# A change to a kernel

A Trainium2 kernel in raw Bass. Each change is traced through the code before it is run; then its result is given, and at the end why.

## The inputs

From the reference program:

~~~python
D_MODEL = 1024
BATCH = 1
SEQ = 512
DEPTH = 1
DEC_BATCH = 8
DEC_SEQ = 16
PAST_LEN = 512
CHUNK = 64
N_MEM = 256
EPS = 1e-6
GDN_HEADS = 4
GDN_DK = 128
GDN_DV = 128
GDN_CONV = 4
GDN_QK = GDN_HEADS * GDN_DK
GDN_V = GDN_HEADS * GDN_DV
GDN_CONV_DIM = 2 * GDN_QK + GDN_V
SC_DIM = 256
SC_GROUPS = 4
SC_CONV = 3
SB_HEADS = 4
SB_DH = 64
SB_W = SB_HEADS * SB_DH
SB_BLOCK = 128
D_MIX = GDN_V + SC_DIM + SB_W
IN_SIZES = (GDN_QK, GDN_QK, GDN_V, GDN_V, GDN_HEADS, GDN_HEADS,
            SC_DIM, SC_DIM, SC_DIM, SB_W, SB_W, SB_W)
D_IN = 2 * GDN_QK + 2 * GDN_V + 2 * GDN_HEADS + 3 * SC_DIM + 3 * SB_W
MEM_HEADS = 4
MEM_DH = 128
MEM_W = MEM_HEADS * MEM_DH
D_FF = 2816
FFN_CONV = 3
kernel_name = "hybrid_streaming_encoder_step"
F32 = jnp.float32
~~~

The reference program's inputs, by name, type and shape:

~~~text
x_prompt: float32 [1, 512, 1024]
x_sample: float32 [8, 16, 1024]
mem_prompt: float32 [1, 256, 1024]
state_gdn: float32 [1, 8, 4, 128, 128]
cache_gdn_conv: float32 [1, 8, 3, 1536]
cache_sc_conv: float32 [1, 8, 2, 256]
cache_sb_k: float32 [1, 8, 512, 4, 64]
cache_sb_v: float32 [1, 8, 512, 4, 64]
cache_mem_k: float32 [1, 8, 256, 4, 128]
cache_mem_v: float32 [1, 8, 256, 4, 128]
cache_ffn_conv: float32 [1, 8, 2, 2816]
norm_mix_g: float32 [1, 1024]
w_in: float32 [1, 1024, 3592]
gdn_conv_w: float32 [1, 4, 1536]
gdn_A_log: float32 [1, 4]
gdn_dt_bias: float32 [1, 4]
gdn_norm_g: float32 [1, 128]
sc_conv_w: float32 [1, 3, 256]
sc_norm_g: float32 [1, 256]
sb_norm_g: float32 [1, 256]
w_mix_out: float32 [1, 1024, 1024]
norm_mem_g: float32 [1, 1024]
mem_in_norm_g: float32 [1, 1024]
w_mq: float32 [1, 1024, 512]
w_mk: float32 [1, 1024, 512]
w_mv: float32 [1, 1024, 512]
mq_norm_g: float32 [1, 128]
mk_norm_g: float32 [1, 128]
w_mo: float32 [1, 512, 1024]
norm_ffn_g: float32 [1, 1024]
w_gate: float32 [1, 1024, 2816]
w_up: float32 [1, 1024, 2816]
ffn_conv_w: float32 [1, 3, 2816]
w_down: float32 [1, 2816, 1024]
~~~

## The kernel

This version passes the check below. Parts that the changes do not touch are left out, as marked.

~~~python
import concourse.bass as bass
from concourse import mybir
from contextlib import ExitStack
import math
F32 = mybir.dt.float32
F32R = mybir.dt.float32r
ALU = mybir.AluOpType
ACT = mybir.ActivationFunctionType
AX = mybir.AxisListType
P = 128
D_MODEL, SEQ, DEC_BATCH, DEC_SEQ, PAST_LEN = 1024, 512, 8, 16, 512
KD = D_MODEL // P
TOK = SEQ + DEC_BATCH * DEC_SEQ
PT = SEQ // P
NT = TOK // P
HALF = TOK // 2
# ... lines 17 to 22 left out
FT = D_FF // P
# ... lines 24 to 26 left out
PAD = 3
RMAX = 14.0
RING = 6
BLK = 2048
LEVELS = 7
# ... lines 32 to 44 left out
ARENA = 16512
R0 = ARENA
R1 = R0 + NT * D_MODEL * 4
R2 = R1 + 2 * KD * TOK * 4
RF = R2 + 5 * BLK * 4
R3 = R2 + 6 * BLK * 4
CQ = R3 + 16 * TOK * 4
KT = CQ + 2 * TOK * 4
YB = KT + 2 * TOK * 4
TILE = 2048
# ... lines 55 to 61 stand in the diff
    ctx = ExitStack()
    with ctx:
        at_r5 = [R5]
        def at(name, shape, offset, dt=F32):
            return nc.alloc_sbuf_tensor_at(name, shape, dt, offset=offset)
        def keep(name, shape, dt=F32):
# ... lines 68 to 70 left out
            t = at(name, shape, at_r5[0], dt)
# ... lines 72 to 77 left out
        xres = at("xres", [P, NT, D_MODEL], R0)
# ... lines 79 to 85 left out
        hhi = at("hhi", [P, KD, TOK], R1, F32R)
        hlo = at("hlo", [P, KD, TOK], R1 + KD * TOK * 4, F32R)
# ... lines 88 to 120 left out
        wraw = [at(f"wraw{n}", [P, BLK], R2 + BLK * 4 * n) for n in range(3)]
# ... lines 122 to 139 left out
        gmem = at("gmem", [P, D_MODEL], R3 + 30720)
        xn2 = [at(f"xn2{n}", [P, D_MODEL], R3 + 34816 + 4096 * n) for n in range(2)]
        junk2 = at("junk2", [P, D_MODEL], R3 + 43008)
        gffn = at("gffn", [P, D_MODEL], R3 + 47104)
        probs = [at(f"probs{n}", [P, HEADS, N_MEM], R3 + 30720 + 4096 * n) for n in range(2)]
        probT = [at(f"probT{n}", [P, HEADS, 2, P], R3 + 38912 + 4096 * n) for n in range(2)]
        qz = [at(f"qz{n}", [P, HEADS, P], (EARLY + 12288, R5 + 11520)[n]) for n in range(2)]
        oms = at("oms", [P, HEADS, P], R3 + 30720)
        mkout = at("mkout", [P, 2, 512], R3 + 51200)
        pz = [at(f"pz{n}", [P, HEADS, 2, P], RF + 2 * TILE * n) for n in range(2)]
# ... lines 150 to 163 stand in the diff
        scC = at("scC", [P, 2, TOK], at_r5[0] - 2 * TOK * 4)
        w8pad = at("w8pad", [P, KD, 32], MEMV)
        memkT = keep("memkT", [P, HEADS, N_MEM])
        assert at_r5[0] == MEMV
        memv = keep("memv", [P, 2, 512])
        at_cb = at_r5[0]
        cb = [keep(f"cb{n}", [P, 672]) for n in range(2)]
        LTb = [at(f"LTb{n}", [P, HEADS, BLOCK], at_cb + BT * n) for n in range(NT)]
        smp_v, smp_kb, smp_kd = [at(f"smp_{n}", [P, HEADS, P], o) for n, o in
                                 (("v", at_cb), ("kb", at_cb + 2688), ("kd", RF + 3 * TILE))]
        xn3 = [at(f"xn3{n}", [P, D_MODEL], at_r5[0] - 2 * 2688 - 4096 * (2 - n)) for n in range(2)]
        junk3 = at("junk3", [P, D_MODEL], at_r5[0] - 2 * 2688)
        ident = keep("ident", [P, P])
        ones = keep("ones", [P, P])
        uptri = keep("uptri", [P, P])
        up16 = keep("up16", [P, P])
        same16 = keep("same16", [P, P])
# ... lines 181 to 187 stand in the diff
        newm = keep("newm", [P, 224])
        newi = keep("newi", [P, 224])
        own8 = keep("own8", [P, DEC_BATCH])
# ... lines 191 to 221 left out
        fcw = flanes[:, 0:FT * 3].rearrange("p (a b) -> p a b", b=3)
        cacheF = flanes[:, FT * 3:FT * 19].rearrange("p (a b) -> p a b", b=16)
        fcst = at("fcst", [P, FT, 18], R5 + 1696)
        assert at_r5[0] <= 229344, at_r5[0]
        bank = [ctx.enter_context(nc.psum_tensor(f"bank{b}", [P, 512], F32)) for b in range(8)]
        bank_full = [sem(f"bank_full{b}") for b in range(8)]
        bank_free = [sem(f"bank_free{b}") for b in range(8)]
        w_loaded = [sem(f"w_loaded{n}") for n in range(3)]
        s = {n: sem(n) for n in (
# ... lines 231 to 233 left out
            "l2_ready", "ratio_act", "ratio_ready", "decay_row", "decay_src", "beta_src", "gates", "gates_act", "dif_ready", "dt_ready", "dtu_ready", "small_exp",
            "lt_ready", "xt0_ready", "xb_ready", "xt_zero", "lb_ready", "lm_ready", "kd_ready", *[f"v_cache_loaded{n}" for n in range(DEC_BATCH)],
            *[f"k_cache_loaded{n}" for n in range(DEC_BATCH)], "yb_ready", "apart_zero", "apart_ready", "A_ready", "q_blocks", "past_ready", "st_loaded", "vm_ready", "sqf_ready", "rf_ready", "y_ready",
# ... lines 237 to 243 stand in the diff
            return bank[b][:, :].rearrange("p (a b) -> p a b", a=4)
        def conv_s(t):
            return t[:, PAD + SEQ:PAD + SEQ + DEC_BATCH * (PAD + DEC_SEQ)].rearrange("p (b t) -> p b t", b=DEC_BATCH)
        def apart(t, n):
            return t.rearrange("p a (b c t) -> p a b c t", b=DEC_BATCH // 2, c=2)[:, :, :, n, :]
        def act_slots(n):
            j = n % (FIRST + KD)
            return (first_hi[:, j, :], first_lo[:, j, :]) if j < FIRST else (hhi[:, j - FIRST, :], hlo[:, j - FIRST, :])
# ... lines 252 to 264 left out
        use = {}
# ... lines 266 to 270 left out
        def filled(eng, key):
            b, n = use[key]
            eng.wait_ge(bank_full[b], n)
            return b
        def evacuated(eng, key):
            b, n = use[key]
            eng.wait_ge(bank_free[b], n)
# ... lines 278 to 286 left out
        def passed(eng, key):
            kind, what = ends[key]
            if kind == "bank":
                filled(eng, what)
            else:
                eng.wait_ge(s["kstep"], what)
        def quarter(t, c, k):
# ... lines 294 to 301 stand in the diff
            return len(blocks) - 1
        def rows(w, k0, nk, c0):
            blocks.append((w[k0 * P:(k0 + nk) * P, c0:c0 + 512].rearrange("(k p) c -> p k c", p=P), nk, 512))
# ... lines 305 to 313 left out
        B_MQ = [cols(A["w_mq"], 256 * n) for n in range(2)]
        B_MV = [rows(A["w_mv"], k, 4, 0) for k in (0, 4)]
        B_MO = [[rows(A["w_mo"], 0, 4, 512 * h)] for h in range(2)]
# ... lines 317 to 323 stand in the diff
                return whi_gate[:, :].rearrange("p (k c) -> p k c", k=nk)
            return t[i % len(t)][:, 0:nk * n].rearrange("p (k c) -> p k c", k=nk)
        NI = 20
        SB_ITEMS = [("p", h, i) for i in range(PT) for h in (0, 1)] + [("s", p, None) for p in range(4)] \
# ... lines 328 to 331 left out
        UNITS = [(name, i, c, h) for name, i in [("sC", B_SC), ("sx", B_SX)] + [(("qkv", n), b) for n, b in enumerate(B_QKV)]
# ... lines 333 to 344 left out
        def _(pe):
# ... lines 346 to 355 left out
            def done(ins, key):
                ins.then_inc(bank_full[use[key][0]], 1)
# ... lines 358 to 361 left out
            def across(name, i, hi, lo, cs=(0, 1), ready=lambda c, k: None):
                lo_cut(pe, i)
                wh, wl = wv(whi, i), wv(wlo, i)
                for c in cs:
                    keys = [(name, c, h) for h in range(2)]
                    bs = [take(k) for k in keys]
                    for k in range(KD):
                        ready(c, k)
                        for w, parts in ((wh, (hi, lo)), (wl, (hi,))):
                            for h in range(2):
                                for a in parts:
                                    ins = T.matmul(bank[bs[h]][:, 0:HALF], w[:, k, c * P:(c + 1) * P],
                                                   a[:, k, h * HALF:(h + 1) * HALF],
                                                   start=(k == 0 and w is wh and a is hi),
                                                   stop=(k == KD - 1 and w is wl))
                                if k == KD - 1 and w is wl:
                                    done(ins, keys[h])
                ends[i] = ("bank", keys[1])
# ... lines 380 to 410 left out
            def down(name, half, blks, left, tiles, ready=None, behind=lambda i: None, cut=lo_cut):
# ... lines 412 to 415 left out
                for i in blks:
                    cut(pe, i)
                    wh, wl = wv(whi, i), wv(wlo, i)
                    for kk in range(blocks[i][1]):
                        if ready:
                            ready(half, k)
                        hi, lo = left(half, k)
# ... lines 423 to 436 left out
            def rows_tiles(name, half, blks, left, ts):
# ... lines 438 to 440 left out
                for i in blks:
# ... lines 442 to 444 left out
                    for b, t in zip(bs, ts):
                        tt = slice(t * P, (t + 1) * P)
                        for kk in range(blocks[i][1]):
                            hi, lo = left(half, k + kk)
# ... lines 449 to 467 left out
            def scores(n):
                kind, x, i = SB_ITEMS[n]
# ... lines 470 to 480 left out
                for b2 in range(2):
                    bt = 2 * x + b2
                    pe.wait_ge(s[f"k_cache_loaded{bt}"], 16)
                    for hp in range(2):
                        g = 2 * b2 + hp
                        r = slice(32 * g, 32 * g + 32)
                        last = T.matmul(bank[zo][r, :], qbl[:, hp, bt, :], kTs[bt][:, hp, :], start=True, stop=True)
                        if g == 3:
                            done(last, ("z", n, 0))
                        last = T.matmul(bank[zn][r, 0:P], qbl[:, hp, bt, :], kT[:, hp, SEQ:TOK], start=True, stop=True)
                        if g == 3:
                            done(last, ("z", n, 1))
            def turn_probs(n):
                kind, x, i = SB_ITEMS[n]
                pe.wait_ge(s["A_ready"], n + 1)
                nb = i + 1 if kind == "p" else 5
                lo = 640 - nb * P
# ... lines 498 to 521 left out
            def values(n):
                kind, x, i = SB_ITEMS[n]
# ... lines 524 to 578 left out
            across(("cq", 0), B_CQ, hhi, hlo, ready=lambda c, k: pe.wait_ge(s["hlo_ready"], k + 1) if c == 0 else None)
# ... lines 580 to 977 left out
                    rows_tiles("mo", half, B_MO[half], lambda h, k: (omhi[:, k, :], omlo[:, k, :]), (n,))
# ... lines 979 to 1007 left out
            across_half(("gate", 0), B_GU[0][0], 0)
            turn_norm3(4)
            across_half(("up", 0), B_GU[0][1], 0)
            for n in range(3, NT):
                for g in range(2):
# ... lines 1013 to 1020 stand in the diff
                    o = bank[take(key)][:, 0:HALF]
                    for k in range(half_block):
                        T.matmul(o, w[0][:, k, :], a[0][:, k, :], start=(k == 0), stop=False)
                        T.matmul(o, w[0][:, k, :], a[1][:, k, :], start=False, stop=False)
                        ins = T.matmul(o, w[1][:, k, :], a[0][:, k, :], start=False, stop=(k == half_block - 1))
                    done(ins, key)
# ... lines 1027 to 1039 stand in the diff
                product((name, "p5"), t_part(0), s_part(0))
# ... lines 1041 to 1054 stand in the diff
                return act_slots(FT * h + k)
            down("dn", 0, B_DN[0], left_a, NT, ready_a)
            down("dn", 1, B_DN[1], left_a, NT, ready_a)
        @block.sync
        def _(sp):
            D = sp.dma_start
            def load_w(i):
                if i >= 3:
                    passed(sp, i - 3)
                D(wv(wraw, i), blocks[i][0]).then_inc(w_loaded[i % 3], 16)
            D(gains[:, :, :], A["gains"]).then_inc(s["gains_loaded"], 16)
            D(wv(wraw, 0)[:, 0:2, :], blocks[0][0][:, 0:2, :]).then_inc(s["w_first"], 16)
            for p in range(X_PARTS):
                if p == 1:
                    D(wv(wraw, 0)[:, 2:4, :], blocks[0][0][:, 2:4, :]).then_inc(w_loaded[0], 16)
                D(xT[:, 2 * p:2 * p + 2, :], A["xT"][:, 2 * p:2 * p + 2, :]).then_inc(s[f"x_loaded{p}"], 16)
            load_w(1)
            D(lanes[:, :], A["lanes"]).then_inc(s["small_loaded"], 16)
            load_w(2)
            D(mrow[0][:, :], A["mem_prompt"][0:P, :]).then_inc(s["mrow_loaded"], 16)
            D(mrow[1][:, :], A["mem_prompt"][P:2 * P, :]).then_inc(s["mrow_loaded"], 16)
            def load_mem_k(bt):
                D(kmT[bt][:, :, :], A["cache_mem_k"][bt]).then_inc(s[f"k_cache_loaded{bt}"], 16)
            def load_k(bt):
                D(kTs[bt][:, :, :], A["cache_sb_k"][bt]).then_inc(s[f"k_cache_loaded{bt}"], 16)
            def load_v(bt):
                D(vraw[bt][:, :, :], A["cache_sb_v"][bt].rearrange("(j p) c -> p j c", p=P)).then_inc(s[f"v_cache_loaded{bt}"], 16)
            for i in range(3, B_OUT[0][0]):
# ... lines 1083 to 1103 left out
                if i == B_QKV[1]:
                    for t in range(NT):
                        evacuated(sp, ("ck", 0, t))
                    for col, name in ((0, "sb_k"), (256, "sb_v")):
                        D(O["p_" + name].rearrange("(t p) c -> p t c", p=P), ckv[:, 0:PT, col:col + 256])\
                            .then_inc(s["out_sb"], 16)
                        D(O["s_" + name], ckv[:, PT, col:col + 256]).then_inc(s["out_sb"], 16)
            sp.wait_ge(s["conv_done"], 14)
            D(O["gdn_conv"], cst[:, :, :]).then_inc(s["out_rows"], 16)
            D(O["sc_conv"], scst[:, :, :]).then_inc(s["out_rows"], 16)
# ... lines 1114 to 1116 left out
            for bt in range(DEC_BATCH):
                D(stS[:, bt, :, :], A["state_gdn"][bt].rearrange("h k v -> k h v")).then_inc(s["st_loaded"], 16)
# ... lines 1119 to 1121 left out
            D(xres[:, 0:PT, :], A["x_prompt"].rearrange("(t p) c -> p t c", p=P)).then_inc(s["xres_loaded"], 16)
            D(xres[:, PT, :], A["x_sample"]).then_inc(s["xres_loaded"], 16)
            D(O["p_gdn_state"].rearrange("h k v -> k h v"), stP[(PT - 1) % 2][:, :, :]).then_inc(s["out_pstate"], 16)
# ... lines 1125 to 1127 left out
            for bt in range(DEC_BATCH):
                D(O["s_gdn_state"][bt].rearrange("h k v -> k h v"), stS[:, bt, :, :]).then_inc(s["out_sstate"], 16)
            D(memT[:, :, :], A["memT"]).then_inc(s["memT_loaded"], 16)
            load_mem_k(2)
            load_w(B_OUT[1][1])
            sp.wait_ge(s["ylo_ready"], 8)
            D(gmem[:, :], A["norm_mem_g"].partition_broadcast(P)).then_inc(s["gm_loaded"], 16)
            D(flanes[:, :], A["flanes"]).then_inc(s["f_loaded"], 16)
            for bt in (3, 4):
                load_mem_k(bt)
            for i in range(B_MK[0], B_MO[0][0] + 1):
                load_w(i)
                if i == B_MQ[1]:
                    D(gffn[:, :], A["norm_ffn_g"].partition_broadcast(P)).then_inc(s["gm_loaded"], 16)
                    for t in range(2):
                        evacuated(sp, ("mk", 0, t))
                    D(O["p_mem_k"].rearrange("(t p) c -> p t c", p=P), mkout[:, :, :]).then_inc(s["out_mk"], 16)
# ... lines 1145 to 1153 left out
            passed(sp, B_MV[1])
# ... lines 1155 to 1158 left out
            for t in range(2):
                evacuated(sp, ("mv", 0, t))
            D(O["p_mem_v"].rearrange("(t p) c -> p t c", p=P), memv[:, :, :]).then_inc(s["out_mv"], 16)
            load_w(B_GU[0][0])
# ... lines 1163 to 1168 stand in the diff
            for i in range(B_DN[0][0] + 2, NB):
                load_w(i)
            for half in range(2):
                for t in range(NT):
                    evacuated(sp, ("dn", half, t))
                    c = slice(512 * half, 512 * half + 512)
                    dst = O["y_prompt"][t * P:(t + 1) * P, c] if t < PT else O["y_sample"][:, c]
                    D(dst, xres[:, t, c]).then_inc(s["out_y"], 16)
            for name, n in (("out_sb", 4), ("out_mk", 1), ("out_mv", 1), ("out_rows", 2), ("out_frows", 1),
                            ("out_pstate", 1), ("out_sstate", DEC_BATCH), ("out_y", 2 * NT)):
                sp.wait_ge(s[name], 16 * n)
        @block.gpsimd
        def _(pool):
            G = nc.gpsimd
            chain = [0]
            def link(ins):
                chain[0] += 1
                ins.then_inc(s["pool_chain"], 1)
                pool.wait_ge(s["pool_chain"], chain[0])
            sel = G.affine_select
            upper, lower = half64(0), half64(1)
            G.memset(epsc[:, :], EPS).then_inc(s["eps_ready"], 1)
            G.memset(ones[:, :], 1.0).then_inc(s["ones_ready"], 1)
# ... lines 1192 to 1194 left out
            def cut_lo(i):
                pool.wait_ge(s["w_hi_ready"], i + 1)
                G.tensor_tensor(wv(wlo, i), wv(wraw, i), wv(whi, i).bitcast(F32), ALU.subtract)\
                    .then_inc(s["w_lo_ready"], 1)
# ... lines 1199 to 1202 left out
            G.tensor_tensor(add4[:, :], add4[:, :], ident[:, 96:104], ALU.add).then_inc(s["add4_ready"], 1)
            pool.wait_ge(s["small_loaded"], 16)
            G.tensor_copy(w8pad[:, :, 0:8], w8raw[:, :, :]).then_inc(s["w8_ready"], 1)
# ... lines 1206 to 1236 left out
            for l in range(LEVELS):
                up = lmask[:, l + 1, :] if l < LEVELS - 1 else uptri[:, :]
# ... lines 1239 to 1247 left out
            G.tensor_scalar(newi[:, :], newm[:, :], -1.0, 1.0, ALU.mult, ALU.add).then_inc(s["consts"], 1)
# ... lines 1249 to 1296 left out
            G.memset(apart_q[:, :, :, :], 0.0).then_inc(s["apart_zero"], 1)
# ... lines 1298 to 1305 left out
            for n, f in enumerate(GN):
# ... lines 1307 to 1309 left out
                G.tensor_tensor(mxlo[:, f, :], mixed(f), mxhi[:, f, :].bitcast(F32), ALU.subtract)\
                    .then_inc(s["ylo_ready"], 1)
            passed(pool, B_MV[1])
            for n in range(2):
                ins = G.memset(pz[n][:, :, :, :], 0.0)
            ins.then_inc(s["pz_ready"], 1)
            for n in range(3):
                for g in range(2):
                    evacuated(pool, ("norm3", n, g))
# ... lines 1319 to 1324 stand in the diff
            e = act_e
            chain = [0]
            def link(ins):
                chain[0] += 1
                ins.then_inc(s["act_chain"], 1)
                e.wait_ge(s["act_chain"], chain[0])
            def cut_hi(i):
                e.wait_ge(w_loaded[i % 3], 16 * (i // 3 + 1))
                if i == B_GU[0][0]:
# ... lines 1334 to 1344 stand in the diff
            def hi_part(kind, n, dst):
                for g in range(2):
                    b = filled(e, (kind, n, g))
                    V(dst[:, 4 * g:4 * g + 4], quad(b), ACT.Copy).then_inc(s["h_hi_ready"], 1)
# ... lines 1349 to 1352 left out
            def token_hi(p):
                e.wait_ge(s[f"x_loaded{p}"], 16)
                for k in (2 * p, 2 * p + 1):
                    V(xhi[:, k, :], xT[:, k, :], ACT.Copy, scale=gains[:, 0, k:k + 1]).then_inc(s["xhi_ready"], 1)
# ... lines 1357 to 1361 left out
            e.wait_ge(w_loaded[0], 16)
            V(whi[0][:, BLK // 2:BLK], wraw[0][:, BLK // 2:BLK], ACT.Copy).then_inc(s["w_hi_ready"], 1)
# ... lines 1364 to 1378 left out
            for k in range(KD):
                e.wait_ge(s["hf_ready"], k + 1)
                V(hhi[:, k, :], xT[:, k, :], ACT.Copy).then_inc(s["hhi_ready"], 1)
            b = filled(e, ("rcol", 0))
            V(rcol[:, :], bank[b][:, 0:8 * NT].rearrange("p (t e) -> p t e", e=8)[:, :, 0], ACT.Copy).then_inc(bank_free[b], 1)
            evacuated(e, ("rcol", 0))
            for t in range(NT):
                b = filled(e, ("ck", 0, t))
                V(ckv[:, t, :], bank[b][:, :], ACT.Copy, scale=rcol[:, t:t + 1]).then_inc(bank_free[b], 1)
# ... lines 1388 to 1393 left out
            def gate(ct):
                e.wait_ge(s["conv_done"], ct + 3)
                V(cb[ct % 2][:, PAD:PAD + TOK], qkvz[:, ct, :], ACT.Sigmoid).then_inc(s["sig_ready"], 1)
            def conv_half(ct, key, h):
                t = cb[ct % 2]
                b = filled(e, key)
                if h == 0:
                    V(t[:, PAD:PAD + HALF], bank[b][:, 0:HALF], ACT.Copy).then_inc(bank_free[b], 1)
                    return
                V(t[:, PAD + HALF:PAD + SEQ], bank[b][:, 0:SEQ - HALF], ACT.Copy)
                V(conv_s(t)[:, :, PAD:], bank[b][:, SEQ - HALF:HALF].rearrange("p (b t) -> p b t", b=DEC_BATCH),
                  ACT.Copy).then_inc(bank_free[b], 1)
            def to_conv(ct, keys):
                conv_half(ct, keys[0], 0)
                conv_half(ct, keys[1], 1)
# ... lines 1409 to 1414 left out
            def sb_in(n):
                kind, x, i = SB_ITEMS[n]
# ... lines 1417 to 1428 left out
            def sb_turned(n):
                nb = SB_ITEMS[n][2] + 1 if SB_ITEMS[n][0] == "p" else 5
                for g in range(at_banks(n)):
                    b = filled(e, ("AT", n, g))
                    w = min(4, nb - 4 * g) * P
                    V(att_t[n % DEEP][:, 512 * g:512 * g + w], bank[b][:, 0:w], ACT.Copy).then_inc(bank_free[b], 1)
            def to_sbuf_half(dst, key, h):
                b = filled(e, key)
                V(dst[:, h * HALF:(h + 1) * HALF], bank[b][:, 0:HALF], ACT.Copy).then_inc(bank_free[b], 1)
# ... lines 1438 to 1446 left out
            def keys_out():
                for hp in range(2):
                    for g, (c0, w) in enumerate(((0, SEQ), (SEQ, P))):
                        b = filled(e, ("kT", hp, g))
                        V(kT[:, hp, c0:c0 + w], bank[b][:, 0:w], ACT.Copy).then_inc(bank_free[b], 1)
            def to_yc(hp):
                b = filled(e, ("oc", hp))
                V(yc[:, hp, 0:SEQ], bank[b][:, :], ACT.Copy).then_inc(bank_free[b], 1)
# ... lines 1455 to 1462 left out
            def values_out(n):
# ... lines 1464 to 1467 left out
                V(ovs[x % 2][:, :], bank[b][:, 0:P], ACT.Copy).then_inc(bank_free[b], 1)
# ... lines 1469 to 1563 left out
            for l in range(1, LEVELS - 1):
                for i in TILES_AT[l]:
                    b = filled(e, ("Y", l, i))
                    V(Xb[i][:, :, :], packed(b), ACT.Copy).then_inc(bank_free[b], 1)
# ... lines 1568 to 1570 left out
            for i in range(PT):
                b = filled(e, ("X", LEVELS - 2, i))
                V(Xb[i][upper, :, :], packed(b)[upper, :, :], ACT.Copy).then_inc(bank_free[b], 1)
            for i in range(PT):
                b = filled(e, ("Y", LEVELS - 1, i))
                V(Xb[i][lower, :, :], packed(b)[lower, :, :], ACT.Copy, scale=-1.0).then_inc(bank_free[b], 1)
# ... lines 1577 to 1588 left out
            def vn_part(i):
                b = filled(e, ("vn", i))
                V((smp_vn if i == PT else scr[8 + i % 2])[:, :, :], quad(b), ACT.Copy).then_inc(bank_free[b], 1)
            def o_part(i):
                b = filled(e, ("o", i) if i < PT else ("oT", 0))
                V(qkvz[:, 0:HEADS, i * P:(i + 1) * P], quad(b), ACT.Copy).then_inc(bank_free[b], 1)
# ... lines 1595 to 1603 left out
            def y_hi(n):
                e.wait_ge(s["y_ready"], n + 1)
                V(mxhi[:, GN[n], :], mixed(GN[n]), ACT.Copy).then_inc(s["yhi_ready"], 1)
# ... lines 1607 to 1609 left out
            for i in range(PT):
# ... lines 1611 to 1617 left out
                elif i == 1:
                    b = filled(e, ("o", PT))
                    V(smp_o[:, :, :], quad(b), ACT.Copy).then_inc(bank_free[b], 1)
# ... lines 1621 to 1669 left out
            for t in range(2):
                b = filled(e, ("memkT", t))
                V(memkT[:, :, t * P:(t + 1) * P], quad(b), ACT.Copy).then_inc(bank_free[b], 1)
# ... lines 1673 to 1698 left out
            def om_part(i):
                b = filled(e, ("om", i))
                V(omhi[:, :, i * P:(i + 1) * P], quad(b), ACT.Copy).then_inc(s["om_hi"], 1)
# ... lines 1702 to 1727 left out
            V(oms[:, :, :], quad(b), ACT.Copy).then_inc(bank_free[b], 1)
# ... lines 1729 to 1731 left out
            square_rows(3, 12, "mo", junk3)
            norm_hi("norm3", 2)
            square_rows(4, 12, "mo", junk3)
            cut_hi(27)
            norm_hi("norm3", 3)
            def act_hi(n):
                half, k = divmod(n, FT)
                if n >= FIRST + KD:
# ... lines 1740 to 1754 stand in the diff
                        for c0 in range(2):
                            conv_half(c0, (("gate", 0), c0, 0), 0)
                        norm_hi("norm3", 4)
                        for c0 in range(2):
# ... lines 1759 to 1767 stand in the diff
                    e.wait_ge(s["ffn_conv"], ct + 1)
                    V(act[:, ct, :], act[:, ct, :], ACT.Silu).then_inc(s["ffn_silu"], 1)
                if j == 0:
                    filled(e, (("gate", 0), 1, 1))
# ... lines 1772 to 1778 stand in the diff
                if n % 4 == 3 and n >= KD and nxt < NB:
                    cut_hi(nxt)
                    nxt += 1
            while nxt < NB:
                cut_hi(nxt)
                nxt += 1
        @block.vector
        def _(dve):
            V = nc.vector
            chain = [0]
            def link(ins):
                chain[0] += 1
# ... lines 1791 to 1796 stand in the diff
            for t in cb:
                V.memset(t[:, 0:PAD], 0.0)
            def lo_part(kind, n, hi, lo):
                for g in range(2):
                    lo_part.count += 1
                    dve.wait_ge(s["h_hi_ready"], lo_part.count)
                    b, _ = use[(kind, n, g)]
                    V.tensor_tensor(lo[:, 4 * g:4 * g + 4], quad(b), hi[:, 4 * g:4 * g + 4].bitcast(F32), ALU.subtract)\
# ... lines 1805 to 1809 left out
            def hidden_lo(k):
                dve.wait_ge(s["hhi_ready"], k + 1)
                V.tensor_tensor(hlo[:, k, :], xT[:, k, :], hhi[:, k, :].bitcast(F32), ALU.subtract).then_inc(s["hlo_ready"], 1)
            def token_lo(k):
                dve.wait_ge(s["xhi_ready"], k + 1)
                V.scalar_tensor_tensor(out=xlo[:, k, :], in0=xT[:, k, :], scalar=gains[:, 0, k:k + 1],
                                       in1=xhi[:, k, :].bitcast(F32), op0=ALU.mult, op1=ALU.subtract).then_inc(s["xlo_ready"], 1)
# ... lines 1817 to 1869 left out
            def conv(t, out, w, taps, state, npads):
                first = PAD + 1 - taps
                ts, os = conv_s(t), out[:, SEQ:TOK].rearrange("p (b t) -> p b t", b=DEC_BATCH)
                keep_n = taps - 1
                V.tensor_copy(state[:, 0:keep_n], t[:, PAD + SEQ - keep_n:PAD + SEQ])
                V.tensor_copy(state[:, keep_n:].rearrange("p (b t) -> p b t", b=DEC_BATCH),
                              ts[:, :, PAD + DEC_SEQ - keep_n:])
                for k in range(taps):
                    a, bb = t[:, first + k:first + k + SEQ], ts[:, :, first + k:first + k + DEC_SEQ]
                    if k == 0:
                        V.tensor_scalar(out[:, 0:SEQ], a, w[:, 0:1], None, ALU.mult)
                        ins = V.tensor_scalar(os, bb, w[:, 0:1], None, ALU.mult)
                    else:
                        V.scalar_tensor_tensor(out=out[:, 0:SEQ], in0=a, scalar=w[:, k:k + 1], in1=out[:, 0:SEQ],
                                               op0=ALU.mult, op1=ALU.add)
                        ins = V.scalar_tensor_tensor(out=os, in0=bb, scalar=w[:, k:k + 1], in1=os,
                                                     op0=ALU.mult, op1=ALU.add)
                    if k < taps - 1:
                        link(ins)
                return ins
            def pads(t, cache, n):
                link(V.tensor_copy(conv_s(t)[:, :, PAD - n:PAD], cache.rearrange("p (b t) -> p b t", b=DEC_BATCH)))
            def gdn_conv(ct):
# ... lines 1893 to 1898 left out
                conv(t, qkvz[:, ct, :], gcw[:, ct, :], 4, cst[:, ct, :], 3).then_inc(s["conv_done"], 1)
# ... lines 1900 to 1903 left out
            def short_conv(c):
# ... lines 1905 to 1919 left out
                conv(t, yb[:, c, :], scw[:, c, :], 3, scst[:, c, :], 2).then_inc(s["conv_done"], 1)
# ... lines 1921 to 1924 left out
            def weights(n):
                kind, x, i = SB_ITEMS[n]
# ... lines 1927 to 1958 left out
            def query_norm(i):
                dve.wait_ge(s["decay_row"], i + 1)
                V.tensor_tensor(rsrc[i % 2][0][:, :, :], rsrc[i % 2][0][:, :, :], qdiag[i % 2][:, :, :], ALU.add)                    .then_inc(s["decay_src"], 1)
# ... lines 1962 to 2049 left out
            for l in range(1, LEVELS - 1):
                if l == 1:
                    gate_yb(1, 0)
                for i in TILES_AT[l]:
                    b = filled(dve, ("dX", l, i))
                    if l < last_level(i):
                        V.tensor_tensor(XTb[i][:, :, :], XTb[i][:, :, :], packed(b), ALU.subtract).then_inc(bank_free[b], 1)
# ... lines 2057 to 2128 left out
            def add_res(name, half, t):
                b = filled(dve, (name, half, t))
                c = slice(512 * half, 512 * half + 512)
                V.tensor_tensor(xres[:, t, c], xres[:, t, c], bank[b][:, :], ALU.add).then_inc(bank_free[b], 1)
            def scaled_rows(kind, n, base, g, xn):
                evacuated(dve, ({"norm2": "out", "norm3": "mo"}[kind], 1, n))
                dve.wait_ge(s["rstd_ready"], {"norm2": 1, "norm3": 1 + NT}[kind] + n)
# ... lines 2136 to 2194 left out
            def om_part(i):
                dve.wait_ge(s["om_hi"], i + 1)
                b, _ = use[("om", i)]
                c = slice(i * P, (i + 1) * P)
                V.tensor_tensor(omlo[:, :, c], quad(b), omhi[:, :, c].bitcast(F32), ALU.subtract).then_inc(bank_free[b], 1)
# ... lines 2200 to 2202 left out
            for n in range(2):
                V.tensor_copy(apart(qz[n][:, :, :], n), apart(qm[:, :, SEQ:TOK], n)).then_inc(s["qz_ready"], 1)
# ... lines 2205 to 2255 left out
            def act_lo(n):
                half, k = divmod(n, FT)
                dve.wait_ge(s["ahi_ready"], n + 1)
                hi, lo = act_slots(n)
                V.tensor_tensor(lo, act[:, k, :], hi.bitcast(F32), ALU.subtract).then_inc(s["alo_ready"], 1)
            def token_sums():
# ... lines 2262 to 2269 left out
                dve.wait_ge(s["quarters"], 2)
                raw = [t[:, :, :] for t in sraw]
                link(V.tensor_tensor(raw[0], x(1, 0), x(1, 1), ALU.add))
                V.tensor_tensor(raw[2], x(0, 0), x(1, 0), ALU.subtract)
                link(V.tensor_tensor(raw[1], raw[0], x(0, 0), ALU.subtract))
                V.tensor_tensor(raw[3], x(0, 1), raw[1], ALU.subtract).then_inc(s["s_raw"], 4)
            def token_sums_lo():
                for n in range(4):
# ... lines 2278 to 2336 stand in the diff
                        ct = 2 * j + c
                        dve.wait_ge(s["ffn_silu"], ct + 1)
# ... lines 2339 to 2354 stand in the diff
                if n % 4 == 3 and n >= KD:
                    cut_lo(nxt)
                    nxt += 1
            for i in range(nxt, NB):
                cut_lo(i)
# ... lines 2360 to 2406 left out
    for name, shape, _ in _OUTS:
# ... lines 2408 to 2416 left out
~~~

## The check

Each version is built for the chip and then run in the instruction-level simulator with its race detector on. The run must end, and the outputs must be finite and agree with the reference within bounds. A version can fail by a data race, a semaphore race, a deadlock, NaN or inf, wrong values, a read of memory that it has not written, or a refusal by the build. The simulator fills memory that was never written with NaN and refuses most reads of bytes that still belong to an earlier tile. The race detector takes semaphore waits and drains, with what follows from them, as order. Queue order serves between TensorE's matmuls and transposes, except in the row-tile case below; on another engine it does not order a compute instruction's write after an earlier compute instruction's read, whatever the distance. It also counts as data races, when nothing orders them, two engines on one PSUM bank and 32-partition quadrant, reads included; two matmuls from different row tiles of one tiling mode into one bank and quadrant; and two Pool instructions in which different Q7 cores both read or both write the same 16 partitions, the cores being counted from each operand's start partition. A wait on an engine's compute instruction covers its earlier compute instructions. Most reads of SBUF or PSUM bytes last written under another tensor's name are refused, padding included.

## Change 1, to the kernel above

~~~diff
--- before.py
+++ after.py
@@ -55,7 +55,7 @@
 DEEP = 4
 FIRST = 3
 WARM = 18
-SEVEN = range(1, 9)
+SEVEN = {"gate": range(2, 10), "up": range(1, 10)}
 R5 = R3 + FT * TOK * 4
 MEMV = R5 + NT * 2048 + 2 * TOK * 4 + HEADS * N_MEM * 4
 def hybrid_step(nc, A, O):
@@ -150,14 +150,11 @@
         act = at("act", [P, FT, TOK], R3)
         half_block = KD // 2
         S_HI = [EARLY + 5120 * n for n in range(3)] + [R3 + 51200]
-        S_LO = [R5 + 3328 + 5120 * n for n in range(3)] + [R3 + 46080]
+        S_LO = [R5 + 3328 + 5120 * n for n in range(3)]
         shi = [at(f"shi{n}", [P, half_block, HALF], o, F32R) for n, o in enumerate(S_HI)]
-        slo = [at(f"slo{n}", [P, half_block, HALF], o, F32R) for n, o in enumerate(S_LO)]
-        sraw = [at(f"sraw{n}", [P, half_block, HALF], o) for n, o in enumerate(S_LO)]
         u1, u2, u3 = [at(f"u{n + 1}", [P, HALF], R5 + 3328 + 15360 + HALF * 4 * n) for n in range(3)]
         u4 = at("u4", [P, HALF], RF + 3 * TILE)
-        traw = at("traw", [P, 3, half_block, P], RF)
-        tlo = at("tlo", [P, 3, half_block, P], RF, F32R)
+        v1, v2, v3 = [at(f"v{n + 1}", [P, HALF], R0 + 12288 + HALF * 4 * n) for n in range(3)]
         first_hi, first_lo = [at(f"first_{n}", [P, FIRST, TOK], EARLY + FIRST * TOK * 4 * i, F32R) for i, n in enumerate(("hi", "lo"))]
         ckv = keep("ckv", [P, NT, 512])
         yc = keep("yc", [P, 2, TOK])
@@ -181,7 +178,13 @@
         same64 = keep("same64", [P, P])
         lmask = keep("lmask", [P, LEVELS, P])
         at_ones = at_r5[0] - (5 + LEVELS) * P * 4
-        thi = at("thi", [P, 3, half_block, P], at_ones, F32R)
+        T_AT = {"gate": (R0, R0 + 6144), "up": (RF, at_ones)}
+        traw = {n: at(f"traw_{n}", [P, 3, half_block, P], o[0]) for n, o in T_AT.items()}
+        tlo = {n: at(f"tlo_{n}", [P, 3, half_block, P], o[0], F32R) for n, o in T_AT.items()}
+        thi = {n: at(f"thi_{n}", [P, 3, half_block, P], o[1], F32R) for n, o in T_AT.items()}
+        S_LO.append(at_r5[0])
+        slo = [at(f"slo{n}", [P, half_block, HALF], o, F32R) for n, o in enumerate(S_LO)]
+        sraw = [at(f"sraw{n}", [P, half_block, HALF], o) for n, o in enumerate(S_LO)]
         xq = {(0, 0): at("xq11", [P, half_block, HALF], RF), (0, 1): at("xq12", [P, half_block, HALF], at_ones),
               (1, 0): at("xq21", [P, half_block, HALF], R3 + 51200), (1, 1): at("xq22", [P, half_block, HALF], R3 + 46080)}
         bident = keep("bident", [P, BLOCK])
@@ -237,7 +240,8 @@
             "yhi_ready", "ylo_ready", "xres_loaded", "gm_loaded", "f_loaded", "qroot_ready", "qscale_ready",
             "max_ready", "prob_ready", "om_hi", "qz_ready", "ffn_conv", "ffn_silu", "ahi_ready",
             "alo_ready", "out_sb", "out_mk", "out_mv", "out_rows", "out_frows", "out_pstate", "out_sstate",
-            "quarters", "s_raw", "s_hi", "s_lo", "t_raw", "t_hi", "t_lo", "out_y", "dve_chain", "act_chain", "pool_chain")}
+            "quarters", "s_raw", "s_hi", "s_lo", *[f"t{n}_{k}" for n in ("raw", "hi", "lo") for k in ("gate", "up")],
+            "rows_kept", "rows_back", "out_y", "dve_chain", "act_chain", "pool_chain")}
         def flat(t):
             return t[:, :, :].rearrange("p a b -> p (a b)")
         def quad(b):
@@ -294,8 +298,10 @@
             return t[:, half_block * k:half_block * (k + 1), HALF * c:HALF * (c + 1)]
         def corner(t, k, c):
             return t[:, half_block * k:half_block * (k + 1), P * c:P * (c + 1)]
-        def up_block(j):
-            return B_GU[j][1]
+        def gu_block(kind, j):
+            return B_GU[j][1 if kind == "up" else 0]
+        def seventh(kind, j):
+            return j - SEVEN[kind][0] + 1
         blocks = []
         def cols(w, c0, n=256):
             blocks.append((w[:, c0:c0 + n].rearrange("(k p) c -> p k c", p=P), KD, n))
@@ -317,7 +323,8 @@
         B_GU = [(cols(A["w_gate"], 256 * n), cols(A["w_up"], 256 * n)) for n in range(FT // 2)]
         B_DN = [[rows(A["w_down"], k, min(4, FT - k), 512 * h) for k in range(0, FT, 4)] for h in range(2)]
         NB = len(blocks)
-        SEVEN_BLOCKS = [up_block(j) for j in SEVEN]
+        SEVEN_BLOCKS = {gu_block(kind, j): (kind, j) for kind in SEVEN for j in SEVEN[kind]}
+        kept = nc.dram_tensor("kept_rows", (P, NT, D_MODEL), F32).ap()
         def wv(t, i):
             _, nk, n = blocks[i]
             if t is whi and i == B_GU[0][0]:
@@ -1013,8 +1020,8 @@
                     evacuated(pe, ("norm3", n, g))
             across_half(("gate", 0), B_GU[0][0], 1)
             across_half(("up", 0), B_GU[0][1], 1)
-            def seven(j):
-                i, name = up_block(j), ("up", j)
+            def seven(kind, j):
+                i, name = gu_block(kind, j), (kind, j)
                 lo_cut(pe, i)
                 wh, wl = wv(whi, i), wv(wlo, i)
                 def product(key, w, a):
@@ -1027,13 +1034,13 @@
                 def w_part(k, c):
                     return corner(wh, k, c), corner(wl, k, c)
                 def t_part(n):
-                    return thi[:, n], tlo[:, n]
+                    return thi[kind][:, n], tlo[kind][:, n]
                 def x_part(c, k):
                     return quarter(hhi, c, k), quarter(hlo, c, k)
                 def s_part(n):
                     return shi[n], slo[n]
                 product((name, "p1"), w_part(0, 0), x_part(0, 0))
-                pe.wait_ge(s["t_lo"], j - SEVEN[0] + 1)
+                pe.wait_ge(s["tlo_" + kind], seventh(kind, j))
                 pe.wait_ge(s["s_lo"], 4)
                 product((name, "p6"), t_part(1), s_part(1))
                 product((name, "p7"), w_part(0, 1), s_part(2))
@@ -1041,14 +1048,14 @@
                 product((name, 0, 0), w_part(1, 0), x_part(0, 1))
                 product((name, 0, 1), t_part(2), x_part(1, 1))
                 product((name, 1, 0), w_part(1, 1), s_part(3))
-                use[name, 1, 1] = use[name, 1, 0]
+                use[name, 1, 1] = use[name, 1, 0] if kind == "up" else use[name, "p5"]
                 ends[i] = ("bank", (name, 1, 0))
             for j in range(1, FT // 2):
-                across(("gate", j), B_GU[j][0], hhi, hlo)
-                if j in SEVEN:
-                    seven(j)
-                else:
-                    across(("up", j), B_GU[j][1], hhi, hlo)
+                for kind in ("gate", "up"):
+                    if j in SEVEN[kind]:
+                        seven(kind, j)
+                    else:
+                        across((kind, j), gu_block(kind, j), hhi, hlo)
             def ready_a(h, k):
                 pe.wait_ge(s["alo_ready"], FT * h + k + 1)
             def left_a(h, k):
@@ -1163,6 +1170,17 @@
             filled(sp, ("ms", PT, 1))
             load_mem_v(7)
             for i in range(B_GU[0][1], B_DN[0][0] + 2):
+                if i == B_GU[1][1]:
+                    for t in range(NT):
+                        for half in range(2):
+                            evacuated(sp, ("mo", half, t))
+                    D(kept, xres[:, :, :]).then_inc(s["rows_kept"], 16)
+                if i == B_DN[0][0]:
+                    last = SEVEN["gate"][-1]
+                    passed(sp, gu_block("gate", last))
+                    sp.wait_ge(s["ffn_conv"], 2 * last + 2)
+                    sp.wait_ge(s["rows_kept"], 16)
+                    D(xres[:, :, :], kept).then_inc(s["rows_back"], 16)
                 load_w(i)
             sp.wait_ge(s["ffn_conv"], FT)
             D(O["ffn_conv"], fcst[:, :, :]).then_inc(s["out_frows"], 16)
@@ -1319,6 +1337,22 @@
             for k in range(2):
                 G.tensor_tensor(xq[0, k][:, :, :], quarter(hhi, 0, k).bitcast(F32), quarter(hlo, 0, k).bitcast(F32), ALU.add)\
                     .then_inc(s["quarters"], 1)
+            def weight_sums(kind, j):
+                i, t = gu_block(kind, j), traw[kind]
+                pool.wait_ge(w_loaded[i % 3], 16 * (i // 3 + 1))
+                passed(pool, gu_block(kind, j - 1))
+                w = wv(wraw, i)
+                G.tensor_tensor(t[:, 0], corner(w, 0, 1), corner(w, 0, 0), ALU.subtract)
+                G.tensor_tensor(corner(w, 0, 1), corner(w, 1, 1), corner(w, 0, 1), ALU.subtract).then_inc(s["traw_" + kind], 1)
+                pool.wait_ge(s["traw_" + kind], 2 * seventh(kind, j) - 1)
+                link(G.tensor_tensor(t[:, 1], corner(w, 1, 1), t[:, 0], ALU.subtract))
+                G.tensor_tensor(t[:, 2], corner(w, 1, 0), t[:, 1], ALU.subtract).then_inc(s["traw_" + kind], 1)
+            pool.wait_ge(s["s_raw"], 4)
+            weight_sums("up", 1)
+            pool.wait_ge(s["rows_kept"], 16)
+            for j in SEVEN["gate"]:
+                weight_sums("gate", j)
+                weight_sums("up", j)
         @block.scalar
         def _(act_e):
             V = nc.scalar.activation
@@ -1334,11 +1368,13 @@
                     filled(e, ("ms", PT, 1))
                 elif i >= 2:
                     passed(e, i - 2)
-                if i in SEVEN_BLOCKS:
-                    e.wait_ge(s["t_raw"], SEVEN_BLOCKS.index(i) + 1)
+                kind, j = SEVEN_BLOCKS.get(i, (None, 0))
+                if kind:
+                    e.wait_ge(s["traw_" + kind], 2 * seventh(kind, j) - 1)
                 V(wv(whi, i), wv(wraw, i), ACT.Copy).then_inc(s["w_hi_ready"], 1)
-                if i in SEVEN_BLOCKS:
-                    V(thi[:, :, :, :], traw[:, :, :, :], ACT.Copy).then_inc(s["t_hi"], 1)
+                if kind:
+                    e.wait_ge(s["traw_" + kind], 2 * seventh(kind, j))
+                    V(thi[kind][:, :, :, :], traw[kind][:, :, :, :], ACT.Copy).then_inc(s["thi_" + kind], 1)
             def rstd(col, n=1, width=D_MODEL, sem="rstd_ready"):
                 link(V(stat[:, 1, col:col + n], stat[:, 0, col:col + n], ACT.Ln, bias=epsc[:, :], scale=1.0 / width))
                 V(stat[:, 2, col:col + n], stat[:, 1, col:col + n], ACT.Exp, scale=-0.5).then_inc(s[sem], 1)
@@ -1740,15 +1776,26 @@
                     passed(e, ("dn",) + divmod(n - FIRST - KD, FT))
                 elif n >= FIRST:
                     filled(e, (("up", FT // 2 - 1), 1, 1))
+                else:
+                    passed(e, gu_block("up", SEVEN["up"][-1]))
                 evacuated(e, (("up", k // 2), k % 2, 0))
                 evacuated(e, (("up", k // 2), k % 2, 1))
                 V(act_slots(n)[0], act[:, k, :], ACT.Copy).then_inc(s["ahi_ready"], 1)
+            def first_copy(kind, j, t):
+                b = filled(e, ((kind, j), "p1"))
+                V(t[:, :], bank[b][:, 0:HALF], ACT.Copy).then_inc(bank_free[b], 1)
             for j in range(FT // 2):
                 if j == FT // 2 - 1:
                     for n in range(FIRST):
                         act_hi(n)
+                if j in SEVEN["gate"]:
+                    first_copy("gate", j, v1)
+                if j > 0:
+                    cut_hi(gu_block("up", j))
                 for c in range(2):
                     ct = 2 * j + c
+                    if j in SEVEN["gate"]:
+                        continue
                     if ct >= 2:
                         e.wait_ge(s["ffn_conv"], ct - 1)
                     if ct == 0:
@@ -1759,9 +1806,8 @@
                             conv_half(c0, (("gate", 0), c0, 1), 1)
                     elif ct >= 2:
                         to_conv(ct, [(("gate", j), c, h) for h in range(2)])
-                if j in SEVEN:
-                    b = filled(e, (("up", j), "p1"))
-                    V(u1[:, :], bank[b][:, 0:HALF], ACT.Copy).then_inc(bank_free[b], 1)
+                if j in SEVEN["up"]:
+                    first_copy("up", j, u1)
                 cut_hi(28 + 2 * j)
                 for c in range(2):
                     ct = 2 * j + c
@@ -1772,7 +1818,7 @@
                     for n in range(4):
                         e.wait_ge(s["s_raw"], n + 1)
                         V(shi[n][:, :, :], sraw[n][:, :, :], ACT.Copy).then_inc(s["s_hi"], 1)
-                cut_hi(29 + 2 * j)
+            cut_hi(B_DN[0][1])
             nxt = B_DN[0][0] + 2
             for n in range(FIRST, 2 * FT):
                 act_hi(n)
@@ -1791,6 +1837,9 @@
                 ins.then_inc(s["dve_chain"], 1)
                 dve.wait_ge(s["dve_chain"], chain[0])
             def cut_lo(i):
+                kind, j = SEVEN_BLOCKS.get(i, (None, 0))
+                if kind:
+                    dve.wait_ge(s["traw_" + kind], 2 * seventh(kind, j))
                 dve.wait_ge(s["w_hi_ready"], i + 1)
                 V.tensor_tensor(wv(wlo, i), wv(wraw, i), wv(whi, i).bitcast(F32), ALU.subtract)\
                     .then_inc(s["w_lo_dve"], 1)
@@ -2278,59 +2327,87 @@
                     dve.wait_ge(s["s_hi"], n + 1)
                     V.tensor_tensor(slo[n][:, :, :], sraw[n][:, :, :], shi[n][:, :, :].bitcast(F32), ALU.subtract)\
                         .then_inc(s["s_lo"], 1)
-            def weight_sums(j):
-                i = up_block(j)
-                dve.wait_ge(w_loaded[i % 3], 16 * (i // 3 + 1))
-                passed(dve, up_block(j - 1))
-                w = wv(wraw, i)
-                V.tensor_tensor(traw[:, 0], corner(w, 0, 1), corner(w, 0, 0), ALU.subtract)
-                link(V.tensor_tensor(corner(w, 0, 1), corner(w, 1, 1), corner(w, 0, 1), ALU.subtract))
-                link(V.tensor_tensor(traw[:, 1], corner(w, 1, 1), traw[:, 0], ALU.subtract))
-                V.tensor_tensor(traw[:, 2], corner(w, 1, 0), traw[:, 1], ALU.subtract).then_inc(s["t_raw"], 1)
-            def weight_sums_lo(j):
-                dve.wait_ge(s["t_hi"], j - SEVEN[0] + 1)
-                V.tensor_tensor(tlo[:, :, :, :], traw[:, :, :, :], thi[:, :, :, :].bitcast(F32), ALU.subtract)\
-                    .then_inc(s["t_lo"], 1)
+            def weight_sums_lo(kind, j):
+                dve.wait_ge(s["thi_" + kind], seventh(kind, j))
+                V.tensor_tensor(tlo[kind][:, :, :, :], traw[kind][:, :, :, :], thi[kind][:, :, :, :].bitcast(F32), ALU.subtract)\
+                    .then_inc(s["tlo_" + kind], 1)
             def times(ct, h, other):
                 hs = slice(h * HALF, (h + 1) * HALF)
                 return V.tensor_tensor(act[:, ct, hs], act[:, ct, hs], other, ALU.mult)
-            def up_first(j):
-                name = ("up", j)
+            def plus(out, a, b):
+                return V.tensor_tensor(out, a, bank[b][:, 0:HALF], ALU.add)
+            def add_p6(name, t1, t2):
                 evacuated(dve, (name, "p1"))
                 b = filled(dve, (name, "p6"))
-                V.tensor_tensor(u2[:, :], u1[:, :], bank[b][:, 0:HALF], ALU.add).then_inc(bank_free[b], 1)
+                plus(t2[:, :], t1[:, :], b).then_inc(bank_free[b], 1)
+            def add_p7(name, t2, t3):
+                evacuated(dve, (name, "p6"))
+                b = filled(dve, (name, "p7"))
+                plus(t3[:, :], t2[:, :], b).then_inc(bank_free[b], 1)
+                evacuated(dve, (name, "p7"))
             def up_rest(j):
                 name = ("up", j)
-                evacuated(dve, (name, "p6"))
-                b = filled(dve, (name, "p7"))
-                V.tensor_tensor(u3[:, :], u2[:, :], bank[b][:, 0:HALF], ALU.add).then_inc(bank_free[b], 1)
-                evacuated(dve, (name, "p7"))
                 b = filled(dve, (name, "p5"))
-                V.tensor_tensor(u4[:, :], u3[:, :], bank[b][:, 0:HALF], ALU.add)
-                V.tensor_tensor(u2[:, :], u2[:, :], bank[b][:, 0:HALF], ALU.add).then_inc(bank_free[b], 1)
+                plus(u4[:, :], u3[:, :], b)
+                plus(u2[:, :], u2[:, :], b).then_inc(bank_free[b], 1)
                 evacuated(dve, (name, "p5"))
                 dve.wait_ge(s["ffn_silu"], 2 * j + 2)
                 times(2 * j + 1, 1, u4[:, :])
                 for c, h, t in ((0, 0, u1), (0, 1, u3), (1, 0, u2)):
                     b = filled(dve, (name, c, h))
-                    link(V.tensor_tensor(t[:, :], t[:, :], bank[b][:, 0:HALF], ALU.add))
+                    link(plus(t[:, :], t[:, :], b))
                     times(2 * j + c, h, t[:, :]).then_inc(bank_free[b], 1)
+            def to_conv(c, h, t, b):
+                if h == 0:
+                    return plus(cb[c][:, PAD:PAD + HALF], t[:, :], b)
+                n = SEQ - HALF
+                V.tensor_tensor(cb[c][:, PAD + HALF:PAD + SEQ], t[:, 0:n], bank[b][:, 0:n], ALU.add)
+                return V.tensor_tensor(conv_s(cb[c])[:, :, PAD:], t[:, n:HALF].rearrange("p (b t) -> p b t", b=DEC_BATCH),
+                                       bank[b][:, n:HALF].rearrange("p (b t) -> p b t", b=DEC_BATCH), ALU.add)
+            def gate_conv(ct):
+                for h in range(2):
+                    evacuated(dve, (("gate", ct // 2), ct % 2, h))
+                conv(cb[ct % 2], act[:, ct, :], fcw[:, ct, :], 3, fcst[:, ct, :], 2).then_inc(s["ffn_conv"], 1)
+            def gate_rest(j):
+                name = ("gate", j)
+                b = filled(dve, (name, "p5"))
+                to_conv(1, 1, v3, b)
+                plus(v2[:, :], v2[:, :], b).then_inc(bank_free[b], 1)
+                evacuated(dve, (name, "p5"))
+                for c in range(2):
+                    pads(cb[c], cacheF[:, 2 * j + c, :], 2)
+                for c, h, t in ((0, 0, v1), (0, 1, v3), (1, 0, v2)):
+                    b = filled(dve, (name, c, h))
+                    to_conv(c, h, t, b).then_inc(bank_free[b], 1)
+                    if (c, h) != (0, 0):
+                        gate_conv(2 * j + c)
             token_sums()
             for j in range(FT // 2):
                 if j == FT // 2 - 1:
                     for n in range(FIRST):
                         act_lo(n)
-                for c in range(2):
-                    ct = 2 * j + c
-                    t = cb[ct % 2]
-                    pads(t, cacheF[:, ct, :], 2)
-                    for h in range(2):
-                        evacuated(dve, (("gate", j), c, h))
-                    conv(t, act[:, ct, :], fcw[:, ct, :], 3, fcst[:, ct, :], 2).then_inc(s["ffn_conv"], 1)
-                if j in SEVEN:
-                    up_first(j)
+                if j in SEVEN["gate"]:
+                    add_p6(("gate", j), v1, v2)
+                if j > 0:
+                    cut_lo(gu_block("up", j))
+                if j in SEVEN["gate"]:
+                    add_p7(("gate", j), v2, v3)
+                if j in SEVEN["up"]:
+                    weight_sums_lo("up", j)
+                if j in SEVEN["gate"]:
+                    gate_rest(j)
+                else:
+                    for c in range(2):
+                        pads(cb[c], cacheF[:, 2 * j + c, :], 2)
+                        gate_conv(2 * j + c)
+                if j in SEVEN["up"]:
+                    add_p6(("up", j), u1, u2)
                 cut_lo(28 + 2 * j)
-                if j in SEVEN:
+                if j in SEVEN["up"]:
+                    add_p7(("up", j), u2, u3)
+                if j + 1 in SEVEN["gate"]:
+                    weight_sums_lo("gate", j + 1)
+                if j in SEVEN["up"]:
                     up_rest(j)
                 else:
                     for c in range(2):
@@ -2339,16 +2416,13 @@
                         for h in range(2):
                             b = filled(dve, (("up", j), c, h))
                             times(ct, h, bank[b][:, 0:HALF]).then_inc(bank_free[b], 1)
-                if j + 1 in SEVEN:
-                    weight_sums(j + 1)
                 if j == 0:
                     token_sums_lo()
-                cut_lo(29 + 2 * j)
-                if j + 1 in SEVEN:
-                    weight_sums_lo(j + 1)
+            cut_lo(B_DN[0][1])
             nxt = B_DN[0][0] + 2
             for n in range(FIRST, 2 * FT):
                 if n == FT + 6:
+                    dve.wait_ge(s["rows_back"], 16)
                     for t in range(NT):
                         add_res("dn", 0, t)
                 act_lo(n)
~~~

### Trace

1. Hunks, in order.
- SEVEN becomes gate 2..9, up 1..9.
- slo[3]/sraw[3] leave R3+46080. v1..v3 appear at R0+12288. traw, tlo and thi split per kind: gate at R0 and R0+6144, up at RF and at_ones. S_LO[3] becomes the address after lmask.
- Semaphores are split per kind; rows_kept and rows_back are added; a DRAM tensor kept_rows is added.
- PE: seven(kind, j), with use[gate,1,1] = p5.
- SP: save xres at block B_GU[1][1], restore it at B_DN[0][0].
- Pool: weight_sums moves here from DVE.
- ACT: cut_hi(up j) moves to the top of trip j; first_copy is added; act_hi gains a wait.
- DVE: cut_lo waits on traw; gate sums are written into cb; cuts are reordered; rows_back is awaited.

2. Addresses. HALF = 320, so v = 1280 bytes each, ending at R0+16128; xres takes 5*4096 = 20480. traw_gate 3*4*128*4 = 6144 ends where thi_gate starts, and that ends at R0+12288. No overlap. R5 = 183424, MEMV = 202880, cb starts at 206976, ident at 212352, at_ones = 212864, slo[3] = 219008..224128. It covers bident, newm, newi, own8 (to 221088) and 3040 bytes of tensors from left-out lines. At most 8256 bytes lie between own8 and 229344. What else lies under slo[3] is not printed; the printed masks and norm statistics have no printed use after token_sums.

3. Why move slo[3]? act[18] starts at R3+46080 and is written at j = 9, while slo[3] is needed through up 9. shi[3] at R3+51200 is act[20..21], first written at j = 10 after DVE waits on gate 10 banks, which PE fills after up 9. That is ordered.

4. Block numbers. The old last cut 29+20 = 49 is B_DN[0][0]+1, so B_GU[0][0] = 26, gate j = 26+2j, up j = 27+2j. New cuts: 27, 28, then (29, 30), (31, 32), …, (47, 48), then B_DN[0][1] = 49. None is lost or doubled, on ACT or DVE.

5. Saving xres. SP waits for all ten "mo" evacuations, whose increments sit on the DVE adds writing xres, then stores. Pool waits `rows_kept` 16 before gate 2. Could ACT write v1 sooner? v1 needs p1 of gate 2, which needs the cut of block 30, which needs traw_gate, hence rows_kept. thi_gate, tlo_gate and v2 follow the same chain. The norm3 readers of xres precede gate 1 through the transposes; Pool waits for gate 1 to pass.

6. Restoring. At i = 48 SP waits for gate 9 to pass (PE reads of thi/tlo), `ffn_conv` 20 (DVE reads of v1..v3) and rows_kept. traw readers come before PE's tlo wait. DRAM write before read is ordered by rows_kept. DVE waits rows_back before add_res("dn", 0). xres is read under its own name, fully rewritten. SP's delay at 48 needs only blocks up to 45, already loaded: no cycle.

7. Pool sums. Instruction 1 reads corner(0,1), instruction 2 overwrites it with no wait between. Is that a race? Queue order alone would not settle a write after a read on Pool. Instruction 2 reads those same bytes itself, each Q7 core keeps its own 16 partitions, and each core takes instructions in turn, as the GPSIMD page of the Trainium skill states (core k starts N+1 when it finishes its share of N). The detector's treatment is not shown by a rule; the removed DVE pair had the same access shape, so this remains the residual risk. Instruction 3 reads traw[0]: wait 2s-1 is met only by instruction 2, which covers instruction 1. Instruction 4 reads traw[1] after link. Operands are all SBUF, legal for Pool.

8. Readers of the sums. ACT copies wraw after 2s-1 (corner final) and traw after 2s. For up 1 that is 1 and 2, for gate 9 (s = 8) 15 and 16, for up 9 17 and 18. DVE waits thi, then writes tlo. The next traw write waits until the same kind's previous block passes, so PE has left tlo. For up 1, `s_raw` 4 clears xq11 at RF and xq12 at at_ones.

9. Scratch reuse. u1 was formerly protected by ACT's wait on DVE's t_raw; that is gone. Now, assuming take cycles over eight banks (its line is left out), up j-1's (1,0) at allocation N is followed by seven gate allocations, and p1 of up j is N+8: PE waits for that bank's release, attached to the last times of up_rest(j-1). So u1's ACT write and the DVE writes of u2..u4 follow all old reads. For v1..v3, ACT waited ffn_conv 2j in the previous silu, and DVE waited ffn_silu 2j in up_rest(j-1).

10. cb. At j = 2, DVE writes cb[1] from p5. Old conv readers are covered through ffn_silu 4 → ffn_conv 4. conv(2j) waits releases (0,0), (0,1); conv(2j+1) waits (1,0) and p5, and p5's release on the v2 add covers the to_conv writes. Pads are linked. At j = 10 ACT writes cb again after ffn_conv 19 and 20. Shapes: 192 + 8*16 = 320.

11. Sums. v3+p5 goes to (1,1), v2+p5+(1,0) to (1,0), v1+(0,0), v3+(0,1): the same formulas as up_rest. v2 is read by add_p7 and rewritten after its p7 release; u and v reads wait for the prior write.

12. Deadlock, trip j = 5. ACT: copy gate p1, cut 37 (up 4 passed, traw_up), copy up p1, cut 38, silu. DVE: p6 of gate, cut 37, p7, tlo_up, gate_rest, p6 of up, cut 38, p7, tlo_gate 6, up_rest. PE gate 5: p7 needs the bank of up 4's p6, and (0,0) that of p5, freed by up_rest(4), which waits on nothing of gate 5. Up 5 p6 needs gate p1 (ACT), (0,0) needs gate p5, freed in gate_rest before add_p6(up). Pool alternates gate, up as PE does. Load 38 needs block 35 passed. No cycle. At j = 1, cut 30 needs gate 1 passed and rows_kept, both earlier.

13. j = 10. first_hi covers shi[0..2] (15360 bytes); act_hi(0..2) now waits for up 9 to pass, and first_lo follows ahi_ready. Up 9 needs ACT's j = 9 copies, already issued.

14. Weighing: nothing found fails. The riskiest new access is v/traw/thi over live xres, closed by `pool.wait_ge(s["rows_kept"], 16)` and, on return, `sp.wait_ge(s["ffn_conv"], 2 * last + 2)`. Residual doubts are the Pool overwrite and the unseen bytes under slo[3]. A pass is expected.

Verdict before the run: it passes the check (chance of passing: 76 in 100).

### Result

The version passed the check. It also gave the right result on a Trainium2 chip.

## Why change 1 passed

A near version failed with a data race:

~~~text
RaceCondition: Single-core race (core 0)
WRITE(first_hi_233) without proper synchronization with prior op READ(shi0_222) which is PE instruction #4898, but this WRITE is only synchronized with PE instructions through #4871.
Prior Instruction I-6095 :  PE Matmult out=[dt.float32@bank7_set:[[512, 128], [1, 320]]] in=[dt.float32r@shi0_222_set:[[1280, 128], [1, 320]], dt.float32r@tlo_up_264_set:[[1536, 128], [1, 128]]] start_tensor_calc=False stop_tensor_calc=False tile_size=(128, 128) tile_position=(0, 0) 
[cut]
~~~

From that version to this one:

~~~diff
--- before.py
+++ after.py
@@ -1777,4 +1777,6 @@
                 elif n >= FIRST:
                     filled(e, (("up", FT // 2 - 1), 1, 1))
+                else:
+                    passed(e, gu_block("up", SEVEN["up"][-1]))
                 evacuated(e, (("up", k // 2), k % 2, 0))
                 evacuated(e, (("up", k // 2), k % 2, 1))
~~~

At trip j = 10 ACT runs `act_hi(0)` to `act_hi(2)` before touching any gate 10 bank. They write `first_hi`, which starts at EARLY, where `shi[0]` lies. PE still reads the shi tiles in `seven("up", 9)`. The added `passed(e, gu_block("up", SEVEN["up"][-1]))` makes ACT wait for bank (("up", 9), 1, 0), filled by the last product that reads them.

Without it, ACT's latest wait on up 9 is `first_copy`'s p1; the `evacuated` lines concern products of up 0 and up 1 (`k // 2` for k = 0 to 2). The message fits: ordered through #4871, racing with #4898, a gap of 27. If #4871 ends p1, and only matmuls are numbered, p6 and p7 take 12 each, and #4898 is p5's third matmul: `shi0` with `tlo_up`, neither start nor stop.

The earlier kernel ended its seven-product blocks at up 8. ACT's copies of gate 9 banks, which PE fills afterwards, ordered the write there. Extending "up" to 9 removed that cover, and ACT's cut of block 47, which waits for up 9 to pass, had moved from the end of trip 9 to behind `act_hi` in trip 10. The deciding rule is the check's: a write after another engine's read needs a semaphore wait, or what follows from waits and drains; of PE's own instructions, a wait on one covers only it and earlier ones. The message applies it.

The trace in hindsight. The forecast was right. Step 13 decided it, naming the wait that the near version lacks. One size there is false: "first_hi covers shi[0..2] (15360 bytes)". `first_hi` is 3*640*4 = 7680 bytes, so it covers `shi[0]` and half of `shi[1]`; `first_lo` covers the rest, and the two together make 15360. Step 14 ranked the reuse of xres as riskiest, while the near run broke at step 13's place.

Steps 2 and 9 rested on left-out lines: other tensors under slo[3], and `take` cycling over eight banks. The pass settles for the simulator the bytes under slo[3] and Pool's overwrite of corner(0,1); the chip run gave right results, which does not prove those orders.

To carry over. When a special path is extended by one loop trip, check each buffer that reuses its operands: the wait that used to cover its last reader may have come from the ordinary trip that followed.
